# A change to a kernel

A Trainium2 kernel in Tile for eight cores. Each change is traced through the code before it is run; then its result is given, and at the end why.

## The inputs

From the reference program:

~~~python
D_MODEL = 1024
BATCH = 1
SEQ = 256
DEPTH = 2
HEAD_DIM = 64
MOBA_HEADS = 4
MOBA_BLOCK = 256
MOBA_TOPK = 3
SWA_Q_HEADS = 4
SWA_KV_HEADS = 2
SWA_WINDOW = 128
DIFF_HEADS = 4
DIFF_V_DIM = 2 * HEAD_DIM
A_Q = MOBA_HEADS * HEAD_DIM
B_Q = SWA_Q_HEADS * HEAD_DIM
B_KV = SWA_KV_HEADS * HEAD_DIM
C_QK = DIFF_HEADS * 2 * HEAD_DIM
C_V = DIFF_HEADS * DIFF_V_DIM
N_BRANCH = 3
SPLIT_SIZES = (A_Q, A_Q, A_Q, B_Q, B_KV, B_KV, C_QK, C_QK, C_V, N_BRANCH * D_MODEL)
IN_COLS = A_Q * 3 + B_Q + 2 * B_KV + 2 * C_QK + C_V + N_BRANCH * D_MODEL
D_FF = 2816
FFN_HALF = 0.5
ROPE_THETA = 10000.0
Q_BLOCK = 128
EPS = 1e-6
NEG = -1e30
kernel_name = "hybrid_moba_swa_diff_macaron"
_drawn_inputs = setup_float32
def setup_float32(seed: int = 0) -> dict:
    key = jax.random.key(0)
    ks = jax.random.split(key, 32)
    L, D, F, dh = DEPTH, D_MODEL, D_FF, HEAD_DIM
    def w(k, shape, fan_in):
        return jax.random.normal(k, shape, jnp.float32) * fan_in ** -0.5
    def gain(k, shape):
        return 1.0 + 0.02 * jax.random.normal(k, shape, jnp.float32)
    def small(k, shape, sc):
        return sc * jax.random.normal(k, shape, jnp.float32)
    return {
        "x": jax.random.normal(ks[0], (BATCH, SEQ, D), jnp.float32),
        "ffn1_norm": gain(ks[1], (L, D)),
        "ffn1_w_gate": w(ks[2], (L, D, F), D),
        "ffn1_w_up": w(ks[3], (L, D, F), D),
        "ffn1_w_down": w(ks[4], (L, F, D), F),
        "mix_norm": gain(ks[5], (L, D)),
        "w_in": w(ks[6], (L, D, IN_COLS), D),
        "moba_q_norm": gain(ks[7], (L, dh)),
        "moba_k_norm": gain(ks[8], (L, dh)),
        "swa_q_norm": gain(ks[9], (L, dh)),
        "swa_k_norm": gain(ks[10], (L, dh)),
        "swa_sinks": small(ks[11], (L, SWA_Q_HEADS), 0.5),
        "diff_q_norm": gain(ks[12], (L, dh)),
        "diff_k_norm": gain(ks[13], (L, dh)),
        "diff_lambda_q1": small(ks[14], (L, dh), 0.1),
        "diff_lambda_k1": small(ks[15], (L, dh), 0.1),
        "diff_lambda_q2": small(ks[16], (L, dh), 0.1),
        "diff_lambda_k2": small(ks[17], (L, dh), 0.1),
        "diff_subln": gain(ks[18], (L, DIFF_V_DIM)),
        "w_branch_a": w(ks[19], (L, A_Q, D), A_Q),
        "w_branch_b": w(ks[20], (L, B_Q, D), B_Q),
        "w_branch_c": w(ks[21], (L, C_V, D), C_V),
        "w_out": w(ks[22], (L, D, D), D),
        "ffn2_norm": gain(ks[23], (L, D)),
        "ffn2_w_gate": w(ks[24], (L, D, F), D),
        "ffn2_w_up": w(ks[25], (L, D, F), D),
        "ffn2_w_down": w(ks[26], (L, F, D), F),
    }
def setup_float32(seed=0):
    import zlib
    import numpy as np
    out = dict(_drawn_inputs(seed))
    spreads = {}
    factors = {'ffn1_norm': 3.959,
     'moba_q_norm': 8.0,
     'moba_k_norm': 8.0,
     'swa_q_norm': 8.0,
     'swa_k_norm': 8.0,
     'swa_sinks': 200.0,
     'diff_q_norm': 5.961,
     'diff_k_norm': 5.378,
     'diff_subln': 14.348,
     'ffn2_norm': 5.393}
    for name, (base, spread) in spreads.items():
        noise = np.random.default_rng([zlib.crc32(name.encode()), seed]).standard_normal(out[name].shape)
        drawn = base * np.exp(spread * noise) if base else spread * noise
        out[name] = __import__('jax').numpy.asarray(drawn.astype(out[name].dtype))
    for name, factor in factors.items():
        out[name] = (out[name] * factor).astype(out[name].dtype)
    return out
def setup_inputs():
    return {k: jnp.asarray(v).astype(jnp.bfloat16) for k, v in setup_float32(0).items()}
~~~

## The kernel

This version passes the check below. Parts that the changes do not touch are left out, as marked.

~~~python
import math
import numpy as np
from concourse import mybir
import concourse.bass as bass
A = mybir.ActivationFunctionType
OP = mybir.AluOpType
AX = mybir.AxisListType
F32, F16, BF, I32 = mybir.dt.float32, mybir.dt.float16, mybir.dt.bfloat16, mybir.dt.int32
G = [list(range(8))]
CORES = ("core_a", "core_b", "hbm")
MAGIC = 1597463007.0
def input_shard_spec():
    s = {}
    for f in ("ffn1", "ffn2"):
        s[f + "_w_gate"] = (None, None, CORES)
        s[f + "_w_up"] = (None, None, CORES)
        s[f + "_w_down"] = (None, CORES, None)
    for b in "abc":
        s["w_branch_" + b] = (None, None, CORES)
    s["w_out"] = (None, CORES, None)
    return s
def _constants():
# ... lines 23 to 36 left out
    for c in range(8):
# ... lines 38 to 46 left out
        for h in range(2):
            qa = h * 128 + q
            ok = (k <= qa) & ((qa - k < 128) if swa else True)
            mask[c, :, h, 0] = np.where(ok, 0.0, -1e30)
            qc = h * 128 + par * 64 + (q % 64)
            mask[c, :, h, 1] = np.where(k <= qc, 0.0, -1e30)
    return uni, per, mask.reshape(8, 128, 1024)
class Step:
    def __init__(self, eng, cost, deps, fn, lat, t0):
        self.eng, self.cost, self.fn, self.lat, self.t0 = eng, cost, fn, lat, t0
        self.deps = [d for d in deps if d is not None]
        self.users = []
        self.half = 0
class Order:
    def __init__(self):
        self.steps = []
    def add(self, eng, cost, deps, fn, lat=0.14, t0=0.0):
        s = Step(eng, cost, deps, fn, lat, t0)
        for d in s.deps:
            d.users.append(s)
        s.n = len(self.steps)
        self.steps.append(s)
        return s
    def place(self, prio):
        left = [len(s.deps) for s in self.steps]
        at = [s.t0 for s in self.steps]
        ready = {s for s in self.steps if not s.deps}
        free, seq = {}, []
        while ready:
            first = min(max(at[s.n], free.get(s.eng, 0.0)) for s in ready)
            s = max((s for s in ready if max(at[s.n], free.get(s.eng, 0.0)) <= first + 1e-9),
                    key=lambda s: (-at[s.n] if s.eng == "DMA" else prio[s.n]))
            end = first + s.cost
            free[s.eng] = end
            seq.append((first, s))
            ready.remove(s)
            for u in s.users:
                left[u.n] -= 1
                at[u.n] = max(at[u.n], end + s.lat)
                if left[u.n] == 0:
                    ready.add(u)
        assert len(seq) == len(self.steps)
        return max(t + s.cost for t, s in seq), seq
    def emit(self, tries):
        rank = np.zeros(len(self.steps))
        for s in reversed(self.steps):
            rank[s.n] = s.cost + s.lat + max([rank[u.n] for u in s.users], default=0.0)
        half = np.array([s.half for s in self.steps], dtype=float)
        rng = np.random.RandomState(0)
        best = None
        for b in (0.0, 4.0, -4.0, 10.0, -10.0, 30.0, -30.0):
            r = self.place(rank + b * half)
            if best is None or r[0] < best[0]:
                best, prio = r, rank + b * half
        for i in range(tries):
            p = prio + rng.randn(len(rank)) * (rng.rand(len(rank)) < 0.05) * 8.0
            r = self.place(p)
            if r[0] <= best[0]:
                best, prio = r, p
        for t, s in best[1]:
            s.start = t
            s.fn()
        return best[0]
def kernel(tc, ins, outs):
    nc = tc.nc
    out = outs[0]
    V, S, GP, PE, SY = nc.vector, nc.scalar, nc.gpsimd, nc.tensor, nc.sync
    uni_np, per_np, mask_np = _constants()
    uni_d = nc.inline_tensor(uni_np, name="c_uni")
    per_d = nc.inline_tensor(per_np, name="c_per")
    idb_d = nc.inline_tensor(np.eye(128).astype(mybir.dt.np(BF)), name="c_idb")
    mask_d = nc.inline_tensor(mask_np.astype(mybir.dt.np(BF)), name="c_mask")
    pid = SY.partition_id()
    S.preload_act_table_set("natural_log_exp_and_others")
    x = ins["x"]
    pool = tc.sbuf_pool(name="w", bufs=1)
    w1 = tc.sbuf_pool(name="w1", bufs=1)
    psum = tc.psum_pool(name="ps", bufs=1)
    with pool as pool, w1 as w1, psum as psum:
        def bank(n):
            return psum.tile([128, 512], F32, name="bank" + n, tag="bank" + n)
        def st(shape, dt, name):
            return pool.tile(shape, dt, name=name)
        idb = st([128, 128], BF, "idb")
        uni = st([128, 384], F32, "uni")
        per = st([128, 80], F32, "per")
        xo = st([32, 1024], BF, "xo")
        grow = st([50, 128], BF, "grow")
        S.dma_start(out=idb[:], in_=idb_d[:, :])
        for h in range(2):
            SY.dma_start(out=xo[h * 16:(h + 1) * 16, :], in_=x[0, bass.ds(pid * 16 + h * 128, 16), :])
        for i, n in enumerate(["ffn1_norm", "mix_norm", "ffn2_norm"]):
            S.dma_start(out=grow[i * 16:(i + 1) * 16, :], in_=ins[n][:, :].rearrange("l (c p) -> (l c) p", p=128))
        S.dma_start(out=grow[48:50, :], in_=ins["diff_subln"][:, :])
        W = [dict(), dict()]
        issued = []
        FLY = 3
        od = Order()
        pieces = {}
        def wload(out, in_, key, kb, fly=FLY):
            d = SY.dma_start(out=out, in_=in_)
            n = len(issued)
            if n >= fly:
                tc.add_manual_dep(d.ins, issued[-fly][0].ins.name,
                                  mybir.DependencyInfo(mybir.DependencyClass.Sync, mybir.DependencyReason.DATA),
                                  reason="weight loads in flight")
            s = od.add("DMA", kb * 0.388 if kb > 0 else -kb * 0.728, [issued[-fly][1]] if n >= fly else [], lambda: None,
                       lat=1.6, t0=3.0 + 0.4 * n)
            issued.append((d, s))
            pieces.setdefault(key, []).append(s)
        def load_ffn(l, f):
            w = W[l][f] = dict(
                g=st([128, 8, 384], BF, f"wg{l}{f}"),
                u=st([128, 8, 384], BF, f"wu{l}{f}"),
                d=st([128, 3, 1024], BF, f"wd{l}{f}"),
            )
            gd = ins[f + "_w_gate"][l].rearrange("(c p) n -> p c n", p=128)
            ud = ins[f + "_w_up"][l].rearrange("(c p) n -> p c n", p=128)
            dd = ins[f + "_w_down"][l]
            GP.memset(w["g"][:, :, 352:384], 0.0)
            GP.memset(w["u"][:, :, 352:384], 0.0)
            for m, src in (("g", gd), ("u", ud)):
                for a in (0, 4):
# ... lines 170 to 173 left out
        def load_mix(l):
            w = W[l]
            w["qkv"] = st([128, 8, 576], BF, f"wqkv{l}")
            w["gate"] = st([128, 8, 3, 128], BF, f"wgate{l}")
            w["bab"] = st([64, 8, 128], BF, f"wbab{l}")
            w["bc"] = st([128, 4, 128], BF, f"wbc{l}")
            w["out"] = st([128, 1024], BF, f"wo{l}")
            wi = ins["w_in"][l].rearrange("(c p) n -> p c n", p=128)
            hd = pid // 2
# ... lines 183 to 220 left out
        ones = st([128, 128], BF, "ones")
# ... lines 222 to 227 left out
        S.activation(out=gT[:], in_=gps[:, 0:50], func=A.Copy)
# ... lines 229 to 238 left out
        gsub = st([128, 2], F32, "gsub")
        CG, SG, coef, sinkc = {}, {}, [], []
        def small_tables():
            V.tensor_copy(out=idt[:], in_=idb[:])
            for l in range(2):
                V.tensor_scalar(out=gsub[:, l:l + 1], in0=gT[:, 48 + l:49 + l], scalar1=0.2 + 0.6 * math.exp(-0.3 * l), scalar2=None, op0=OP.mult)
            V.tensor_copy(out=sel16[:], in_=per[:, 0:64])
        def rope_tables(l):
            sflag, mflag = per[:, 64:65], per[:, 65:66]
            g6 = w1.tile([128, 6, 64], F32, name=f"g6_{l}", tag="g6")
            for d, s in ((0, 4), (1, 4), (2, 5), (3, 5)):
                GP.tensor_copy(out=g6[:, d], in_=gb[:, s, l])
            g6t = w1.tile([128, 2, 64], F32, name=f"g6t{l}", tag="g6t")
            for d, m, s in ((4, 0, 2), (5, 1, 3)):
                GP.tensor_scalar(out=g6[:, d], in0=gb[:, s, l], scalar1=sflag, scalar2=None, op0=OP.mult)
                GP.tensor_scalar(out=g6t[:, d - 4], in0=gb[:, m, l], scalar1=mflag, scalar2=None, op0=OP.mult)
            GP.tensor_tensor(out=g6[:, 4:6], in0=g6[:, 4:6], in1=g6t[:], op=OP.add)
            for h in range(2):
                cg = CG[l, h] = st([128, 6, 2, 32], F16 if l else F32, f"cg{l}{h}")
                sg = SG[l, h] = st([128, 6, 2, 32], F16 if l else F32, f"sg{l}{h}")
                cos = uni[:, 128 + h * 64:128 + h * 64 + 32]
                sin = (uni[:, 320 + h * 32:352 + h * 32], uni[:, 128 + h * 64 + 32:128 + h * 64 + 64])
                g4 = g6[:].rearrange("p g (a d) -> p g a d", a=2)
                for a in range(2):
                    GP.tensor_tensor(out=cg[:, :, a], in0=g4[:, :, a], in1=cos.unsqueeze(1).to_broadcast([128, 6, 32]), op=OP.mult)
                    GP.tensor_tensor(out=sg[:, :, a], in0=g4[:, :, 1 - a], in1=sin[a].unsqueeze(1).to_broadcast([128, 6, 32]), op=OP.mult)
        def scalars(l):
            li = 0.8 - 0.6 * math.exp(-0.3 * l)
            lp = w1.tile([128, 2, 64], F32, name=f"lp{l}", tag="lp")
            ls = st([128, 2], F32, f"ls{l}")
            for i in range(2):
                V.tensor_tensor(out=lp[:, i], in0=lb[:, 2 * i, l], in1=lb[:, 2 * i + 1, l], op=OP.mult)
            V.tensor_reduce(out=ls[:], in_=lp[:], axis=AX.X, op=OP.add)
            S.activation(out=ls[:], in_=ls[:], func=A.Exp)
            cf = st([128, 1], F32, f"cf{l}")
            V.scalar_tensor_tensor(out=cf[:], in0=ls[:, 0:1], scalar=li, in1=ls[:, 1:2], op0=OP.add, op1=OP.subtract)
            V.scalar_tensor_tensor(out=cf[:], in0=cf[:], scalar=per[:, 67:68], in1=per[:, 66:67], op0=OP.mult, op1=OP.add)
            coef.append(cf)
            s4 = st([128, 4], F32, f"s4{l}")
            sv = st([128, 1], F32, f"sv{l}")
            sb = st([128, 1], BF, f"sb{l}")
            V.tensor_tensor(out=s4[:], in0=sk[:, l], in1=per[:, 68:72], op=OP.mult)
            V.tensor_reduce(out=sv[:], in_=s4[:], axis=AX.X, op=OP.add)
            V.tensor_scalar(out=sb[:], in0=sv[:], scalar1=8.0, scalar2=per[:, 72:73], op0=OP.mult, op1=OP.add)
            sinkc.append(sb)
        PEe, AC, DV, PO = "PE", "ACT", "DVE", "POOL"
        def act(n):
            return 0.095 + 0.00083 * n
        def dve(n):
            return 0.065 + 0.00104 * n
        class Half:
            def __init__(self, h):
                self.h = h
                self.readers = {b: [] for b in "ABCD"}
                self.x = []
                self.T = {}
            def add(self, eng, cost, deps, fn, lat=0.14, t0=0.0):
                s = od.add(eng, cost, deps, fn, lat, t0)
                s.half = self.h
                return s
            def bank(self, b):
                return bank(f"{self.h}{b}")
            def tile(self, shape, dt, name, tag=None):
                return w1.tile(shape, dt, name=f"{name}_{self.h}", tag=f"{tag or name}_{self.h}")
        def gather(H, sends, dst_shapes, dts):
            h = H.h
            dsts = [w1.tile([s[0], 8, s[1]], dt, name=f"ag{i}_{h}", tag=f"ag{i}_{h}") for i, (s, dt) in enumerate(zip(dst_shapes, dts))]
            with tc.collective(replica_groups=G, shared_outs=[d[:] for d in dsts], sems=1, stream=f"s{h}") as cc:
                (recv,) = cc.sems
                inc = 0
                for d, s in zip(dsts, sends):
                    inc += cc.remote_dma_broadcast_einops(d[:], s, remote_sem=recv, repeat="R p f -> S p R f")
                cc.wait_inc(recv, inc, acquire=[d[:] for d in dsts])
            return dsts
        def alltoall(H, send, F, dt):
            dst = w1.tile([128, 8, F], dt, name=f"aa{H.h}", tag=f"aa{H.h}")
            with tc.collective(replica_groups=G, shared_outs=[dst[:]], sems=1, stream=f"s{H.h}") as cc:
                (recv,) = cc.sems
                inc = cc.remote_dma_broadcast_einops(dst[:], send, remote_sem=recv, rearrange="R p S f -> S p R f")
                cc.wait_inc(recv, inc, acquire=[dst[:]])
            return dst
        def exchange(H, size, deps, fn):
            p = H.add(PO, 0.3, deps, fn, lat=0.3)
            return H.add("DMA", size, [p], lambda: None, lat=0.45)
        def add_rsqrt(H, src, shape, scale, tag, dep, key):
            n = int(np.prod(shape[1:]))
            def ln():
                y = H.T[key] = H.tile(shape, F32, "ry" + tag)
                S.activation(out=y[:], in_=src(), func=A.Ln, scale=scale, bias=eps[:])
            def ex():
                y = H.T[key]
                S.activation(out=y[:], in_=y[:], func=A.Exp, scale=-0.5)
            a = H.add(AC, act(n), [dep], ln)
            return a, H.add(AC, act(n), [a], ex)
        def add_norm(H, l, ni, hl, tmaj):
            h, T = H.h, H.T
            def sq():
                t = T["sq"] = H.tile([128, 8, 16], BF, "sq")
                S.activation(out=t[:], in_=xT[h][:], func=A.Square)
            def xg():
                t = T["xg"] = H.tile([128, 8, 16], F32, "xg")
                gcol = gT[:, ni * 16 + l * 8: ni * 16 + l * 8 + 8]
                V.tensor_tensor(out=t[:], in0=xT[h][:], in1=gcol.unsqueeze(2).to_broadcast([128, 8, 16]), op=OP.mult)
            def ss():
                sp = T["sp"] = H.bank("B")
                for c in range(8):
                    PE.matmul(sp[:, 0:16], lhsT=ones[:], rhs=T["sq"][:, c, :], start=(c == 0), stop=(c == 7))
            a = H.add(AC, act(128), H.x, sq, t0=5.0 + 0.7 * h)
            b = H.add(DV, dve(128), H.x, xg, t0=5.0 + 0.7 * h)
            c = H.add(PEe, 0.25, [a] + H.readers["B"], ss)
            d, e = add_rsqrt(H, lambda: T["sp"][:, 0:16], [128, 16], 1.0 / 1024, "n", c, "rn")
            H.readers["B"] = [d]
            shp = [128, 16, 8] if tmaj else [128, 8, 16]
            ct = (lambda t: t[:].rearrange("p t c -> p c t")) if tmaj else (lambda t: t[:])
            def scale():
                rb = T["rn"][:].unsqueeze(1).to_broadcast([128, 8, 16])
                hi = T["hi"] = H.tile(shp, F16, "xhi")
                if not hl:
                    V.tensor_tensor(out=ct(hi), in0=T["xg"][:], in1=rb, op=OP.mult)
                    T["sends"] = [hi]
                    return
                xn = H.tile([128, 8, 16], F32, "xn", "qsq")
                lo = H.tile(shp, F16, "xlo")
                V.tensor_tensor(out=xn[:], in0=T["xg"][:], in1=rb, op=OP.mult)
                V.tensor_copy(out=ct(hi), in_=xn[:])
                V.tensor_tensor(out=ct(lo), in0=xn[:], in1=ct(hi), op=OP.subtract)
                T["sends"] = [hi, lo]
            def send():
                n = len(T["sends"])
                d = gather(H, [s[:].rearrange("p a b -> p (a b)") for s in T["sends"]], [(128, 128)] * n, [F16] * n)
                if tmaj:
                    T["xs"] = [t[:].rearrange("p r (t c) -> p (r t) c", c=8) for t in d]
                else:
                    T["xs"] = [t[:].rearrange("p r (c t) -> p r c t", c=8) for t in d]
            f = H.add(DV, dve(128) * (3 if hl else 1), [b, e], scale)
            return exchange(H, 0.73 * (2 if hl else 1), [f], send)
        def add_residual(H, lhs, rhs, KT, coef, hp, deps, banks):
            h, T = H.h, H.T
            dt = F32 if hp else F16
            def down(half):
                def f():
                    ps = T["dn", half] = H.bank(banks[half])
                    for cc_ in range(4):
                        c = half * 4 + cc_
                        for k in range(KT):
                            PE.matmul(ps[:, cc_ * 128:(cc_ + 1) * 128], lhsT=lhs(k, c), rhs=rhs(k), start=(k == 0), stop=(k == KT - 1))
                return f
            def evac(eng, half, lo, n):
                def f():
                    if half == 0:
                        T["send"] = w1.tile([128, 8, 8, 16], dt, name=f"send{h}", tag=f"send{h}")
                    sv = T["send"][:].rearrange("p r c t -> p c r t")[:, half * 4 + lo:half * 4 + lo + n]
                    pv = T["dn", half][:, lo * 128:(lo + n) * 128].rearrange("p (c r t) -> p c r t", c=n, r=8)
                    if eng == AC:
                        S.activation(out=sv, in_=pv, func=A.Copy)
                    else:
                        V.tensor_copy(out=sv, in_=pv)
                return f
            d0 = H.add(PEe, 0.068 * 4 * KT, deps + H.readers[banks[0]], down(0))
            d1 = H.add(PEe, 0.068 * 4 * KT, [d0] + deps + H.readers[banks[1]], down(1))
            e0 = H.add(AC, act(512), [d0], evac(AC, 0, 0, 4))
            e1 = H.add(DV, dve(256), [d1, e0], evac(DV, 1, 0, 2), lat=0.05)
            e2 = H.add(AC, act(256), [d1, e0], evac(AC, 1, 2, 2))
            H.readers[banks[0]], H.readers[banks[1]] = [e0], [e1, e2]
            def send():
                T["aa"] = alltoall(H, T["send"][:].rearrange("p r c t -> p r (c t)"), 128, dt)
            x = exchange(H, 1.46 if hp else 0.73, [e0, e1, e2], send)
            if hp:
                def red():
                    r = T["red"] = H.tile([128, 128], F32, "red", "qk")
                    V.tensor_reduce(out=r[:], in_=T["aa"][:].rearrange("p s f -> p f s"), axis=AX.X, op=OP.add)
                r = H.add(DV, dve(1024), [x], red)
            else:
                def red():
                    rp = T["red"] = H.bank("A")
                    for s in range(8):
                        PE.matmul(rp[:, 0:128], lhsT=idt[:], rhs=T["aa"][:, s, :], start=(s == 0), stop=(s == 7))
                r = H.add(PEe, 0.068 * 8, [x] + H.readers["A"], red)
            def upd():
                xf = xT[h][:].rearrange("p c t -> p (c t)")
                V.scalar_tensor_tensor(out=xf, in0=T["red"][:, 0:128], scalar=coef, in1=xf, op0=OP.mult, op1=OP.add)
            u = H.add(DV, dve(128), [r] + H.x, upd)
            if not hp:
                H.readers["A"] = [u]
            H.x = [u]
        def add_sigmoid(H, z, n, tag, dep, gate_mult):
            T = H.T
            def clamp():
                T["z" + tag] = H.tile([128, n], F32, "z" + tag, {"f0": "qt1", "f1": "qsq"}.get(tag))
                V.tensor_scalar(out=T["z" + tag][:], in0=z(), scalar1=-60.0, scalar2=None, op0=OP.max)
            def e1():
                T["s" + tag] = H.tile([128, n], F32, "s" + tag, {"f0": "qt2", "f1": "sg"}.get(tag))
                S.activation(out=T["s" + tag][:], in_=T["z" + tag][:], func=A.Exp, scale=-1.0)
            def ln():
                S.activation(out=T["s" + tag][:], in_=T["s" + tag][:], func=A.Ln, bias=1.0)
            def e2():
                S.activation(out=T["s" + tag][:], in_=T["s" + tag][:], func=A.Exp, scale=-1.0)
            def mul():
                V.tensor_tensor(out=T["s" + tag][:], in0=T["z" + tag][:], in1=T["s" + tag][:], op=OP.mult)
            c = H.add(DV, dve(n), [dep], clamp)
            s = c
# ... lines 440 to 444 left out
        def add_ffn(H, l, f, hl, hp):
            T = H.T
# ... lines 447 to 449 left out
            def proj(m, j, first):
                def fn():
                    xs = T["xs"]
                    if first:
                        T["p" + m] = H.bank("A" if m == "g" else "B")
                    o = T["p" + m][:, j * 128:(j + 1) * 128].rearrange("p (r t) -> p r t", r=8)
                    k, tot = 0, 8 * len(xs)
                    for c in range(8):
                        for xx in xs:
                            PE.matmul(o, lhsT=w[m][:, c, j * 128:(j + 1) * 128], rhs=xx[:, :, c, :], start=(k == 0), stop=(k == tot - 1))
                            k += 1
                return fn
            mm = 0.068 * 8 * nx
            P = {}
# ... lines 464 to 470 left out
            def hm(o, n, tag):
                def fn():
                    T["h" + tag] = H.tile([128, n], F16, "h" + tag, {"f0": "qk"}.get(tag))
                    V.tensor_tensor(out=T["h" + tag][:], in0=T["s" + tag][:], in1=T["pu"][:, o:o + n], op=OP.mult)
                return fn
# ... lines 476 to 478 left out
            K = [128, 128, 96]
            def rhs(k):
                t = T["hf0"][:, k * 128:(k + 1) * 128] if k < 2 else T["hf1"][:]
                return t[:K[k], :]
            add_residual(H, lambda k, c: w["d"][:K[k], k, c * 128:(c + 1) * 128], rhs, 3, 0.5, hp, [h01, h2] + pieces[l, f, "d"], "CD")
        def add_qkv(H, l, hp, kv):
# ... lines 485 to 490 left out
            def pq():
                t = T["pq"] = H.bank("A")
                xs = T["xs"]
                k, tot = 0, 8 * len(xs)
                for c in range(8):
                    for xx in xs:
                        PE.matmul(t[:, 0:384], lhsT=xx[:, :, c], rhs=w["qkv"][:, c, 0:384], start=(k == 0), stop=(k == tot - 1))
                        k += 1
            def pv():
                t = T["pv"] = H.bank("B")
                for c in range(8):
                    PE.matmul(t[:, 0:192], lhsT=T["xs"][0][:, :, c], rhs=w["qkv"][:, c, 384:576], start=(c == 0), stop=(c == 7))
            def pg():
                t = T["pgate"] = H.bank("C")
                for i in range(3):
                    for c in range(8):
                        PE.matmul(t[:, i * 128:(i + 1) * 128], lhsT=w["gate"][:, c, i, :], rhs=T["xs"][0][:, :, c], start=(c == 0), stop=(c == 7))
            def vcopy():
                S.activation(out=kv["v"][h][:], in_=T["pv"][:, 0:192], func=A.Copy)
            def sq():
                t = T["qsq"] = H.tile([128, 6, 64], F32, "qsq")
                S.activation(out=t[:], in_=T["pq"][:, 0:384].rearrange("p (g d) -> p g d", g=6), func=A.Square)
            def ssum():
                t = T["qss"] = H.tile([128, 6], F32, "qss")
                V.tensor_reduce(out=t[:], in_=T["qsq"][:], axis=AX.X, op=OP.add)
            def q6():
                return T["pq"][:, 0:384].rearrange("p (g a d) -> p g a d", g=6, a=2)
            def t1():
                t = T["qt1"] = H.tile([128, 6, 2, 32], d2, f"qt1{l}", "qt1")
                V.tensor_tensor(out=t[:], in0=q6(), in1=CG[l, h][:], op=OP.mult)
            def t2(a):
                def f():
                    if a == 0:
                        T["qt2"] = H.tile([128, 6, 2, 32], d2, f"qt2{l}", "qt2")
                    V.tensor_tensor(out=T["qt2"][:, :, a], in0=q6()[:, :, 1 - a], in1=SG[l, h][:, :, a], op=OP.mult)
                return f
            def radd():
                V.tensor_tensor(out=T["qt1"][:], in0=T["qt1"][:], in1=T["qt2"][:], op=OP.add)
            def qscale():
                t = T["qk"] = H.tile([128, 384], dt, f"qk{l}", "qk")
                V.tensor_tensor(out=t[:].rearrange("p (g d) -> p g d", g=6), in0=T["qt1"][:].rearrange("p g a d -> p g (a d)"),
                                in1=T["rq"][:].unsqueeze(2).to_broadcast([128, 6, 64]), op=OP.mult)
            def trans(kind):
                def f():
                    qk = T["qk"]
                    if kind == 0:
                        t = T["pt0"] = H.bank("D")
                        PE.matmul(t[0:64, 192:320], lhsT=qk[:, 256:320], rhs=ident[dt], start=True, stop=True)
                        PE.matmul(t[0:64, 320:448], lhsT=qk[:, 320:384], rhs=ident[dt], start=True, stop=True)
                    else:
                        t = T["pt0"]
                        PE.matmul(t[:, 0:64], lhsT=qk[:, 0:128], rhs=sel[dt], start=True, stop=True)
                        PE.matmul(t[:, 64:192], lhsT=qk[:, 128:256], rhs=ident[dt], start=True, stop=True)
                return f
            def qT(k):
                def f():
                    pt = T["pt0"]
                    if k == 0:
                        T["qT"] = H.tile([128, 192], dt, f"qT{l}", "qT")
                        V.tensor_copy(out=T["qT"][0:64, 64:192], in_=pt[0:64, 192:320])
                    elif k == 1:
                        S.activation(out=kv["kab"][:, h * 128:(h + 1) * 128], in_=pt[0:64, 320:448], func=A.Copy)
                    elif k == 2:
                        V.tensor_copy(out=T["qT"][:, 0:64], in_=pt[:, 0:64])
                    else:
                        S.activation(out=kv["kc"][:, h * 128:(h + 1) * 128], in_=pt[:, 64:192], func=A.Copy)
                return f
            R = H.readers
# ... lines 559 to 584 left out
        def add_attn(H, l, hp, kv, q0, q1):
            T, h, R = H.T, H.h, H.readers
            K = (h + 1) * 128
# ... lines 588 to 590 left out
            def s_ab():
                t = T["sab"] = H.bank("A")
                PE.matmul(t[:, 0:K], lhsT=T["qT"][0:64, 64:192], rhs=kab[:, 0:K], start=True, stop=False)
                PE.matmul(t[:, 0:K], lhsT=idb[:], rhs=maskb[:, h, 0, 0:K], start=False, stop=True)
                PE.matmul(t[:, K:K + 1], lhsT=idb[:], rhs=sinkc[l][:], start=True, stop=True)
            def s_d():
                t = T["sd"] = H.bank("B")
                for m in range(2):
                    sl = slice(64 * m, 64 * m + 64)
                    PE.matmul(t[sl, 0:K], lhsT=T["qT"][sl, 0:64], rhs=kc[sl, 0:K], start=True, stop=False, skip_group_check=True)
                PE.matmul(t[:, 0:K], lhsT=idb[:], rhs=maskb[:, h, 1, 0:K], start=False, stop=True, skip_group_check=True)
            def smax(i):
                def f():
                    t = T["st", i] = H.tile([128, 4], F32, f"st{i}")
                    V.tensor_reduce(out=t[:, 0:1], in_=T[("sab", "sd")[i]][:, 0:K + 1 - i], axis=AX.X, op=OP.max)
                return f
            def sneg(i):
                def f():
                    t = T["st", i]
                    V.tensor_scalar(out=t[:, 1:2], in0=t[:, 0:1], scalar1=-0.125, scalar2=None, op0=OP.mult)
                return f
            def sexp(i):
                def f():
                    t = T["st", i]
                    p = T["P", i] = H.tile([128, 257 - i], F16, f"P{i}", f"qt{i + 1}")
                    S.activation(out=p[:, 0:K + 1 - i], in_=T[("sab", "sd")[i]][:, 0:K + 1 - i], func=A.Exp, scale=0.125, bias=t[:, 1:2], accum_out=t[:, 2:3])
                return f
            def srec(i):
                def f():
                    t = T["st", i]
                    V.reciprocal(out=t[:, 3:4], in_=t[:, 2:3])
                return f
            def diag(i):
                def f():
                    d = T["D", i] = H.tile([128, 64 if i else 128], F16, f"D{i}")
                    if i:
                        V.tensor_scalar(out=d[:], in0=uni[:, 256:320], scalar1=T["st", i][:, 3:4], scalar2=coef[l][:], op0=OP.mult, op1=OP.mult)
                    else:
                        V.tensor_scalar(out=d[:], in0=uni[:, 0:128], scalar1=T["st", i][:, 3:4], scalar2=None, op0=OP.mult)
                return f
            def ptr(i):
                w = 64 if i else 128
                def f():
                    t = T["pa", i] = H.bank("CD"[1 - i])
                    for kt in range(h + 1):
                        PE.matmul(t[:, kt * w:kt * w + w], lhsT=T["P", i][:, kt * 128:kt * 128 + 128], rhs=T["D", i][:], start=True, stop=True)
                return f
            def acopy(i):
                n = (64 if i else 128) * (h + 1)
                def f():
                    t = T["aT", i] = H.tile([128, 128 if i else 256], F16, f"aT{i}", None if i else "qsq")
                    if i:
                        V.tensor_copy(out=t[:, 0:n], in_=T["pa", i][:, 0:n])
                    else:
                        S.activation(out=t[:, 0:n], in_=T["pa", i][:, 0:n], func=A.Copy)
                return f
            def av(i):
                def f():
                    t = T["po", i] = H.bank("AB"[i])
                    for kt in range(h + 1):
                        if i:
                            PE.matmul(t[:, 0:64], lhsT=vs[kt][:, 64:192], rhs=T["aT", 1][:, kt * 64:kt * 64 + 64], start=(kt == 0), stop=(kt == h))
                        else:
                            PE.matmul(t[0:64, 0:128], lhsT=vs[kt][:, 0:64], rhs=T["aT", 0][:, kt * 128:kt * 128 + 128], start=(kt == 0), stop=(kt == h))
                return f
            sab = H.add(PEe, (0.05 + 0.00045 * K) * (f32 + 1), [q0] + [k["kab"] for k in ks] + R["A"] + [kv["scal"]], s_ab)
            sd = H.add(PEe, (0.05 + 0.00045 * K) * (2 * f32 + 1), [q1] + [k["kc"] for k in ks] + R["B"], s_d)
            av_ = []
            for i, s, b in ((0, sab, "D"), (1, sd, "C")):
                mx = H.add(DV, dve(K), [s], smax(i))
                ng = H.add(DV, 0.07, [mx], sneg(i))
                ex = H.add(AC, act(K) + 0.09, [ng], sexp(i))
                R["AB"[i]] = [mx, ex]
                rc = H.add(DV, 0.08, [ex], srec(i))
                dg = H.add(DV, dve(64 if i else 128), [rc], diag(i))
                pt = H.add(PEe, 0.08 * (h + 1), [dg, ex] + R[b], ptr(i))
                n = (64 if i else 128) * (h + 1)
                cp = H.add(DV if i else AC, dve(n) if i else act(n), [pt], acopy(i))
                R[b] = [cp]
                av_.append(H.add(PEe, 0.08 * (h + 1), [cp] + [k["v"] for k in ks] + R["AB"[i]], av(i)))
            def oabc():
                t = T["oab"] = H.tile([64, 128], F16, "oab")
                S.activation(out=t[:], in_=T["po", 0][0:64, 0:128], func=A.Copy)
            def osq():
                t = T["osq"] = H.tile([128, 64], BF, "osq")
                S.activation(out=t[:], in_=T["po", 1][:, 0:64], func=A.Square)
            def oss():
                t = T["pss"] = H.bank("C")
                PE.matmul(t[:, 0:64], lhsT=ones[:], rhs=T["osq"][:], start=True, stop=True)
            def ocs():
                t = T["oc"] = H.tile([128, 64], F16, "oc")
                V.scalar_tensor_tensor(out=t[:], in0=T["po", 1][:, 0:64], scalar=gsub[:, l:l + 1], in1=T["ro"][:], op0=OP.mult, op1=OP.mult)
            o1 = H.add(AC, act(128), [av_[0]], oabc)
            R["A"] = [o1]
            o2 = H.add(AC, act(64), [av_[1]], osq)
            o3 = H.add(PEe, 0.1, [o2] + R["C"], oss)
            o4, o5 = add_rsqrt(H, lambda: T["pss"][:, 0:64], [128, 64], 1.0 / 128, "o", o3, "ro")
            R["C"] = [o4]
            o6 = H.add(DV, dve(64), [o5], ocs)
            R["B"] = [o6]
            def send():
                T["od"] = gather(H, [T["oc"][:], T["oab"][:]], [(128, 64), (64, 128)], [F16, F16])
            return exchange(H, 0.73, [o1, o6], send)
        def add_merge(H, l, ag, gs):
            T, R = H.T, H.readers
            w = W[l]
            def py():
                oc, oab = T["od"]
                t = T["py"] = H.bank("C")
                for i in range(2):
                    for r in range(4):
                        PE.matmul(t[:, i * 128:(i + 1) * 128], lhsT=w["bab"][:, i * 4 + r, :], rhs=oab[:, i * 4 + r, :], start=(r == 0), stop=(r == 3))
                for r in range(4):
                    PE.matmul(t[:, 256:384].rearrange("p (a t) -> p a t", a=2), lhsT=w["bc"][:, r, :], rhs=oc[:, 2 * r:2 * r + 2, :], start=(r == 0), stop=(r == 3))
            def mul():
                t = T["gm"] = H.tile([128, 384], F16, "gm", "zg")
                V.tensor_tensor(out=t[:], in0=T["sg"][:], in1=T["py"][:, 0:384], op=OP.mult)
            def add1():
                t = T["gm"]
                V.tensor_tensor(out=t[:, 0:128], in0=t[:, 0:128], in1=t[:, 128:256], op=OP.add)
            def add2():
                t = T["gm"]
                m = T["mg"] = H.tile([128, 128], F16, "mg")
                V.tensor_tensor(out=m[:], in0=t[:, 0:128], in1=t[:, 256:384], op=OP.add)
            p = H.add(PEe, 0.068 * 12, [ag] + pieces[l, "mix", "br"] + R["C"], py)
            a = H.add(DV, dve(384), [p, gs], mul)
            R["C"] = [a]
            b = H.add(DV, 0.14, [a], add1)
            c = H.add(DV, 0.14, [b], add2)
            add_residual(H, lambda k, c: w["out"][:, c * 128:(c + 1) * 128], lambda k: T["mg"][:], 1, 1.0, False, [c] + pieces[l, "mix", "out"], "AB")
        def add_out(H):
            T, h, R = H.T, H.h, H.readers
            def ob():
                t = T["ob"] = H.tile([128, 128], BF, "ob")
                V.tensor_copy(out=t[:], in_=xT[h][:].rearrange("p c t -> p (c t)"))
            def send():
                (T["fin"],) = gather(H, [T["ob"][:]], [(128, 128)], [BF])
            def shuf(i):
                def f():
                    if i == 0:
                        T["ot"] = w1.tile([128, 8, 128], BF, name=f"ot{h}", tag=f"aa{h}")
                    sl = slice(i * 4, i * 4 + 4)
                    src = T["fin"][:].rearrange("p r (c t) -> p c r t", c=8)[:, sl]
                    dst = T["ot"][:].rearrange("p c (r t) -> p c r t", t=16)[:, sl]
                    if i == 0:
                        V.tensor_copy(out=dst, in_=src)
                    else:
                        S.activation(out=dst, in_=src, func=A.Copy)
                return f
            def tr(i):
                def f():
                    t = T["pf", i] = H.bank("CD"[i])
                    for c in range(4):
                        PE.matmul(t[:, c * 128:(c + 1) * 128], lhsT=T["ot"][:, i * 4 + c, :], rhs=idb[:], start=True, stop=True)
                return f
            def ev(i):
                def f():
                    if i == 0:
                        T["of"] = w1.tile([128, 1024], BF, name=f"of{h}", tag=f"send{h}")
                    o = T["of"][:, i * 512:(i + 1) * 512]
                    if i:
                        V.tensor_copy(out=o, in_=T["pf", i][:])
                    else:
                        S.activation(out=o, in_=T["pf", i][:], func=A.Copy)
                    SY.dma_start(out=out[0, h * 128:(h + 1) * 128, i * 512:(i + 1) * 512], in_=o)
                return f
            a = H.add(DV, dve(128), H.x, ob)
            x = exchange(H, 0.73, [a], send)
            s0 = H.add(DV, dve(512), [x], shuf(0))
            s1 = H.add(AC, act(512), [x, s0], shuf(1))
            t0 = H.add(PEe, 0.3, [s0] + R["C"], tr(0))
            t1 = H.add(PEe, 0.3, [s1] + R["D"], tr(1))
            H.add(AC, act(512), [t0], ev(0), lat=2.0)
            H.add(DV, dve(512), [t1, t0], ev(1), lat=2.0)
        halves = [Half(h) for h in range(2)]
        H0 = halves[0]
        tb = []
        d = None
        for l in range(2):
            a = H0.add("GP", 9.0 if l == 0 else 7.0, [d or smalls], (lambda l: lambda: rope_tables(l))(l))
            b = H0.add(DV, 1.6, [smalls], (lambda l: lambda: (small_tables() if l == 0 else None, scalars(l)))(l), lat=0.5)
            d = a
            tb.append((a, b))
        for l in range(2):
            hp = l == 0
            dt = F32 if hp else F16
            for H in halves:
                add_ffn(H, l, "ffn1", hp, hp)
            kv = dict(kc=st([128, 256], dt, f"kc{l}"), kab=st([64, 256], dt, f"kab{l}"),
                      v=[st([128, 192], F16, f"v{l}{h}") for h in range(2)], steps=[None, None], tables=tb[l][0], scal=tb[l][1])
            for H in halves:
                q0, q1, gs = add_qkv(H, l, hp, kv)
                ag = add_attn(H, l, hp, kv, q0, q1)
                add_merge(H, l, ag, gs)
            for H in halves:
                add_ffn(H, l, "ffn2", False, False)
        for H in halves:
            add_out(H)
        E_ = mybir.EngineType
        with tc.manual_schedule(engines={E_.PE, E_.Activation, E_.DVE}):
            print("EST", od.emit(60))
~~~

## The check

Each version is built for the chip and then run in the instruction-level simulator with its race detector on. The run must end, and the outputs must be finite and agree with the reference within bounds. A version can fail by a data race, a semaphore race, a deadlock, NaN or inf, wrong values, a read of memory that it has not written, or a refusal by the build. The simulator fills memory that was never written with NaN and refuses most reads of bytes that still belong to an earlier tile. Tile gives a tile its slot at its first write; tiles of one tag take their slots in the order in which the code first writes them, while other ready work may be reordered; a deadlock over slots is found when the kernel is built. The race detector takes semaphore waits and drains, with what follows from them, as order. Queue order serves between TensorE's matmuls and transposes, except in the row-tile case below; on another engine it does not order a compute instruction's write after an earlier compute instruction's read, whatever the distance. It also counts as data races, when nothing orders them, two engines on one PSUM bank and 32-partition quadrant, reads included; two matmuls from different row tiles of one tiling mode into one bank and quadrant; and two Pool instructions in which different Q7 cores both read or both write the same 16 partitions, the cores being counted from each operand's start partition. A wait on an engine's compute instruction covers its earlier compute instructions. Most reads of SBUF or PSUM bytes last written under another tensor's name are refused, padding included.

## Change 1, to the kernel above

~~~diff
--- before.py
+++ after.py
@@ -87,7 +87,7 @@
                     ready.add(u)
         assert len(seq) == len(self.steps)
         return max(t + s.cost for t, s in seq), seq
-    def emit(self, tries):
+    def emit(self, tries, warm):
         rank = np.zeros(len(self.steps))
         for s in reversed(self.steps):
             rank[s.n] = s.cost + s.lat + max([rank[u.n] for u in s.users], default=0.0)
@@ -103,8 +103,13 @@
             r = self.place(p)
             if r[0] <= best[0]:
                 best, prio = r, p
+        end = 0.5
         for t, s in best[1]:
             s.start = t
+            if s.eng == "PE":
+                for i in range(int((t - end - 0.4) / 0.107)):
+                    warm()
+                end = t + s.cost
             s.fn()
         return best[0]
 def kernel(tc, ins, outs):
@@ -123,7 +128,10 @@
     w1 = tc.sbuf_pool(name="w1", bufs=1)
     psum = tc.psum_pool(name="ps", bufs=1)
     with pool as pool, w1 as w1, psum as psum:
+        bank0a = psum.tile([128, 512], F32, name="bank0A")
         def bank(n):
+            if n == "0A":
+                return bank0a[:, 0:384]
             return psum.tile([128, 512], F32, name="bank" + n, tag="bank" + n)
         def st(shape, dt, name):
             return pool.tile(shape, dt, name=name)
@@ -300,16 +308,14 @@
                 return bank(f"{self.h}{b}")
             def tile(self, shape, dt, name, tag=None):
                 return w1.tile(shape, dt, name=f"{name}_{self.h}", tag=f"{tag or name}_{self.h}")
-        def gather(H, sends, dst_shapes, dts):
+        def gather(H, send, shape, dt):
             h = H.h
-            dsts = [w1.tile([s[0], 8, s[1]], dt, name=f"ag{i}_{h}", tag=f"ag{i}_{h}") for i, (s, dt) in enumerate(zip(dst_shapes, dts))]
-            with tc.collective(replica_groups=G, shared_outs=[d[:] for d in dsts], sems=1, stream=f"s{h}") as cc:
+            dst = w1.tile([shape[0], 8, shape[1]], dt, name=f"ag_{h}", tag=f"ag_{h}")
+            with tc.collective(replica_groups=G, shared_outs=[dst[:]], sems=1, stream=f"s{h}") as cc:
                 (recv,) = cc.sems
-                inc = 0
-                for d, s in zip(dsts, sends):
-                    inc += cc.remote_dma_broadcast_einops(d[:], s, remote_sem=recv, repeat="R p f -> S p R f")
-                cc.wait_inc(recv, inc, acquire=[d[:] for d in dsts])
-            return dsts
+                inc = cc.remote_dma_broadcast_einops(dst[:], send, remote_sem=recv, repeat="R p f -> S p R f")
+                cc.wait_inc(recv, inc, acquire=[dst[:]])
+            return dst
         def alltoall(H, send, F, dt):
             dst = w1.tile([128, 8, F], dt, name=f"aa{H.h}", tag=f"aa{H.h}")
             with tc.collective(replica_groups=G, shared_outs=[dst[:]], sems=1, stream=f"s{H.h}") as cc:
@@ -348,30 +354,33 @@
             c = H.add(PEe, 0.25, [a] + H.readers["B"], ss)
             d, e = add_rsqrt(H, lambda: T["sp"][:, 0:16], [128, 16], 1.0 / 1024, "n", c, "rn")
             H.readers["B"] = [d]
-            shp = [128, 16, 8] if tmaj else [128, 8, 16]
-            ct = (lambda t: t[:].rearrange("p t c -> p c t")) if tmaj else (lambda t: t[:])
+            nx = 2 if hl else 1
             def scale():
                 rb = T["rn"][:].unsqueeze(1).to_broadcast([128, 8, 16])
-                hi = T["hi"] = H.tile(shp, F16, "xhi")
+                if tmaj:
+                    t = T["snd"] = H.tile([128, 16, 8, nx], F16, f"xs{nx}t", f"xs{nx}")
+                    parts = [t[:, :, :, k].rearrange("p t c -> p c t") for k in range(nx)]
+                else:
+                    t = T["snd"] = H.tile([128, nx, 8, 16], F16, f"xs{nx}", f"xs{nx}")
+                    parts = [t[:, k] for k in range(nx)]
                 if not hl:
-                    V.tensor_tensor(out=ct(hi), in0=T["xg"][:], in1=rb, op=OP.mult)
-                    T["sends"] = [hi]
+                    V.tensor_tensor(out=parts[0], in0=T["xg"][:], in1=rb, op=OP.mult)
                     return
                 xn = H.tile([128, 8, 16], F32, "xn", "qsq")
-                lo = H.tile(shp, F16, "xlo")
                 V.tensor_tensor(out=xn[:], in0=T["xg"][:], in1=rb, op=OP.mult)
-                V.tensor_copy(out=ct(hi), in_=xn[:])
-                V.tensor_tensor(out=ct(lo), in0=xn[:], in1=ct(hi), op=OP.subtract)
-                T["sends"] = [hi, lo]
+                V.tensor_copy(out=parts[0], in_=xn[:])
+                V.tensor_tensor(out=parts[1], in0=xn[:], in1=parts[0], op=OP.subtract)
             def send():
-                n = len(T["sends"])
-                d = gather(H, [s[:].rearrange("p a b -> p (a b)") for s in T["sends"]], [(128, 128)] * n, [F16] * n)
+                t = T["snd"][:].rearrange("p a b c -> p (a b c)")
+                d = gather(H, t, [128, 128 * nx], F16)[:]
                 if tmaj:
-                    T["xs"] = [t[:].rearrange("p r (t c) -> p (r t) c", c=8) for t in d]
+                    v = d.rearrange("p r (t c k) -> p (r t) c k", c=8, k=nx)
+                    T["xs"] = [v[:, :, :, k] for k in range(nx)]
                 else:
-                    T["xs"] = [t[:].rearrange("p r (c t) -> p r c t", c=8) for t in d]
+                    v = d.rearrange("p r (k c t) -> p k r c t", c=8, k=nx)
+                    T["xs"] = [v[:, k] for k in range(nx)]
             f = H.add(DV, dve(128) * (3 if hl else 1), [b, e], scale)
-            return exchange(H, 0.73 * (2 if hl else 1), [f], send)
+            return exchange(H, 0.73 * nx, [f], send)
         def add_residual(H, lhs, rhs, KT, coef, hp, deps, banks):
             h, T = H.h, H.T
             dt = F32 if hp else F16
@@ -669,8 +678,7 @@
                 R[b] = [cp]
                 av_.append(H.add(PEe, 0.08 * (h + 1), [cp] + [k["v"] for k in ks] + R["AB"[i]], av(i)))
             def oabc():
-                t = T["oab"] = H.tile([64, 128], F16, "oab")
-                S.activation(out=t[:], in_=T["po", 0][0:64, 0:128], func=A.Copy)
+                S.activation(out=osend[h][0:64, 64:192], in_=T["po", 0][0:64, 0:128], func=A.Copy)
             def osq():
                 t = T["osq"] = H.tile([128, 64], BF, "osq")
                 S.activation(out=t[:], in_=T["po", 1][:, 0:64], func=A.Square)
@@ -678,8 +686,7 @@
                 t = T["pss"] = H.bank("C")
                 PE.matmul(t[:, 0:64], lhsT=ones[:], rhs=T["osq"][:], start=True, stop=True)
             def ocs():
-                t = T["oc"] = H.tile([128, 64], F16, "oc")
-                V.scalar_tensor_tensor(out=t[:], in0=T["po", 1][:, 0:64], scalar=gsub[:, l:l + 1], in1=T["ro"][:], op0=OP.mult, op1=OP.mult)
+                V.scalar_tensor_tensor(out=osend[h][:, 0:64], in0=T["po", 1][:, 0:64], scalar=gsub[:, l:l + 1], in1=T["ro"][:], op0=OP.mult, op1=OP.mult)
             o1 = H.add(AC, act(128), [av_[0]], oabc)
             R["A"] = [o1]
             o2 = H.add(AC, act(64), [av_[1]], osq)
@@ -689,14 +696,14 @@
             o6 = H.add(DV, dve(64), [o5], ocs)
             R["B"] = [o6]
             def send():
-                T["od"] = gather(H, [T["oc"][:], T["oab"][:]], [(128, 64), (64, 128)], [F16, F16])
-            return exchange(H, 0.73, [o1, o6], send)
+                T["od"] = gather(H, osend[h][:], [128, 192], F16)
+            return exchange(H, 0.55, [o1, o6], send)
         def add_merge(H, l, ag, gs):
             T, R = H.T, H.readers
             w = W[l]
             def py():
-                oc, oab = T["od"]
-                t = T["py"] = H.bank("C")
+                oc, oab = T["od"][:, :, 0:64], T["od"][0:64, :, 64:192]
+                t = T["py"] = H.bank("A")
                 for i in range(2):
                     for r in range(4):
                         PE.matmul(t[:, i * 128:(i + 1) * 128], lhsT=w["bab"][:, i * 4 + r, :], rhs=oab[:, i * 4 + r, :], start=(r == 0), stop=(r == 3))
@@ -712,19 +719,19 @@
                 t = T["gm"]
                 m = T["mg"] = H.tile([128, 128], F16, "mg")
                 V.tensor_tensor(out=m[:], in0=t[:, 0:128], in1=t[:, 256:384], op=OP.add)
-            p = H.add(PEe, 0.068 * 12, [ag] + pieces[l, "mix", "br"] + R["C"], py)
+            p = H.add(PEe, 0.068 * 12, [ag] + pieces[l, "mix", "br"] + R["A"], py)
             a = H.add(DV, dve(384), [p, gs], mul)
-            R["C"] = [a]
+            R["A"] = [a]
             b = H.add(DV, 0.14, [a], add1)
             c = H.add(DV, 0.14, [b], add2)
-            add_residual(H, lambda k, c: w["out"][:, c * 128:(c + 1) * 128], lambda k: T["mg"][:], 1, 1.0, False, [c] + pieces[l, "mix", "out"], "AB")
+            add_residual(H, lambda k, c: w["out"][:, c * 128:(c + 1) * 128], lambda k: T["mg"][:], 1, 1.0, False, [c] + pieces[l, "mix", "out"], "CD")
         def add_out(H):
             T, h, R = H.T, H.h, H.readers
             def ob():
                 t = T["ob"] = H.tile([128, 128], BF, "ob")
                 V.tensor_copy(out=t[:], in_=xT[h][:].rearrange("p c t -> p (c t)"))
             def send():
-                (T["fin"],) = gather(H, [T["ob"][:]], [(128, 128)], [BF])
+                T["fin"] = gather(H, T["ob"][:], [128, 128], BF)
             def shuf(i):
                 def f():
                     if i == 0:
@@ -763,6 +770,11 @@
             H.add(AC, act(512), [t0], ev(0), lat=2.0)
             H.add(DV, dve(512), [t1, t0], ev(1), lat=2.0)
         halves = [Half(h) for h in range(2)]
+        osend = [st([128, 192], F16, f"osend{h}") for h in range(2)]
+        for h in range(2):
+            GP.memset(osend[h][64:128, 64:192], 0.0)
+        def warm():
+            PE.matmul(bank0a[:, 384:512], lhsT=ones[:], rhs=ones[:], start=True, stop=True)
         H0 = halves[0]
         tb = []
         d = None
@@ -788,4 +800,4 @@
             add_out(H)
         E_ = mybir.EngineType
         with tc.manual_schedule(engines={E_.PE, E_.Activation, E_.DVE}):
-            print("EST", od.emit(60))
+            print("EST", od.emit(60, warm)); print("XCH", [(round(s.start,1),s.half) for s in sorted(od.steps,key=lambda s:s.start) if s.eng=="DMA" and s.lat==0.45])
~~~

### Trace

1. Hunks in order.
 - `emit(self, tries, warm)`: new argument. Before each PE step, `int((t - end - 0.4) / 0.107)` calls to `warm()`.
 - `bank0a`: one permanent PSUM tile. `bank("0A")` returns `bank0a[:, 0:384]`; the other seven banks stay tagged.
 - `gather`: one destination with tag `ag_{h}`, replacing `ag0`/`ag1`.
 - `add_norm`: hi and lo packed into one tile, tag `xs1` or `xs2`; new views for `T["xs"]`.
 - `oabc`, `ocs`: write the persistent `osend[h]` [128,192], columns 64:192 and 0:64.
 - attention `send`, `py`: one gather of 192 columns; `py` moves from bank C to bank A.
 - merge residual: banks "AB" become "CD". `fin`: single gather.
 - `osend` tiles, `GP.memset(osend[h][64:128, 64:192], 0.0)`, and `warm` into `bank0a[:, 384:512]`.
 - final call with `warm`, and a print.

2. Do all users of bank 0A fit in 384 columns? `proj` writes j=0,1,2, so the last is 256:384. `pq` writes 0:384. `s_ab` for half 0 has K=128 and ends at column 129. `av(0)` writes 0:128, `red` 0:128, `py` 256:384 at the last. The merge residual writes `cc_*128` up to 512, and that one left A for "CD". Seven tags plus `bank0a` make 8 banks of 2 KiB, exactly PSUM. The setup uses of `bank` are left out.

3. Can a warm matmul break an accumulation? The Trainium skill's PSUM page says a `first_mm` matmul clears the bits of the whole bank, leaving data alone. `warm` has `start=True` on bank 0A, so an open group there would lose its sum. Emission runs `warm()` only between `s.fn()` calls. In `proj`, k runs 0 to tot-1 in one call (tot=16 with two parts); `pq`, `red`, `s_ab`, `av` and `py` also close their groups within one call. No printed group is open across steps, so only bits of finished groups are cleared.

4. Does a warm matmul collide with a reader of bank 0A? Example: `sexp(0)` on ACT reads columns 0:129 while PE wants 384:512, same bank and quadrants. Both are accesses to the one tensor `bank0a`, and Tile serializes two engines on one bank within a tensor, in whichever order the code issues them. Readers emitted earlier make the warm matmul wait; later ones wait for it. All edges follow program order, so no cycle arises. `ones` is already an operand of `ss`, and lhsT/rhs are [128,128] BF on SBUF: legal. Row tiles: the first matmul of `s_ab` and the first part of `py` use rows 0:64, the other printed ones all 128 rows; no second 64-row tile at partition 64 enters bank 0A.

5. Trip count: with `end = 0.5` and a first PE step at t=5.3, int(4.4/0.107)=41 matmuls. A middle gap of 1.0 gives 5. A negative difference gives an empty range. Every step gets `s.start`, so the final print is defined.

6. Packing in `add_norm`, nx=2. Time-major: tile [128,16,8,2], flattened index t*16+c*2+k, 256 columns. Receiver: `"p r (t c k) -> p (r t) c k"`; r stride 256 equals 16*16, so (r t) merges. `v[:, :, :, 0]` is hi, and `xx[:, :, c]` is 128 tokens with stride 16. Other layout: tile [128,2,8,16], index k*128+c*16+t; receiver `"p r (k c t) -> p k r c t"` agrees. For nx=1 the same views hold with k=0. Values are unchanged, and `parts[1] = xn - parts[0]` keeps its order after the copy.

7. Slot `ag_h`: the largest tile is 8*256*2 = 4096 bytes, the sum of the old 2048+2048. Could the attention gather need the slot while `pg` still has to read `T["xs"][0]`? `ptr(1)` takes `R["C"]`, and `pg` writes bank C; its registration is in the left-out part of `add_qkv`. The old `ag0` had the same two occupants, so this packing introduces no new overlap there. The last reader of `od` is `py`, which the next norm reaches through the residual. No new slot cycle is visible.

8. Attention packing: `oc` = columns 0:64 of [128,8,192]; `oc[:, 2*r:2*r+2, :]` is [128,2,64] against output (a=2, t=64). `oab` = partitions 0:64, columns 64:192. The send reads all of [128,192]: columns 0:64 from `ocs`, partitions 0:64 of 64:192 from `oabc`, the remainder from the Pool memset. So no byte is unwritten. The second layer's writes to `osend` follow the first layer's send by tracked dependencies.

9. Banks: `py` waits on `R["A"]=[o1]`, then `R["A"]=[a]`, and `red` waits on that. The residual waits on `R["C"]=[o4]` and `R["D"]=[cp]`. All bank users keep a reader edge.

10. Added Pool instructions and their neighbours. `GP.memset(osend[h][64:128, 64:192], 0.0)` starts at partition 64. Counted from the operand's start, core 0 writes partitions 64–79, core 1 80–95, core 2 96–111 and core 3 112–127. Other printed Pool instructions start at partition 0: `GP.memset(w["g"][:, :, 352:384], 0.0)` and, in `rope_tables`, `GP.tensor_copy(out=g6[:, d], in_=gb[:, s, l])`. There core 4 writes 64–79, and cores 5 to 7 the rest. Different cores write the same 16 partitions, which is the pair the check counts, stated by partitions and with reads included rather than by bytes.

11. Does anything order that pair? The Trainium skill's GPSIMD page says consecutive Pool instructions are not a barrier between Q7 cores, and asks for a wait on the producer's semaphore when one reads partitions that a different core wrote. `osend` shares no bytes with `g6`, `gb` or `w["u"]`, so no data dependency links them. The `rope_tables` copy needs `gb`, which does not depend on `osend`. The first data dependency on the memset comes from the send, much later. The two new memsets agree with each other, both starting at 64. Whether the builder adds a wait for core overlap alone is not shown by any printed line.

12. Space: `osend` replaces `oc` and `oab` at 384 bytes a half; `xs1`+`xs2` take 768 bytes against 512. Growth is small and the total cannot be formed.

13. Weighing: packing, banks, slots and warm matmuls close by steps 2 to 9. The remaining fault is step 10: a Pool write at partition 64 beside full-height Pool writes without a wait. Met early in the run, it would be reported as a data race. The doubt is whether a builder-made wait separates them. The forecast is a data race, with a pass as the close alternative.

Verdict before the run: it fails with a data race (chance of passing: 45 in 100).

### Result

The version passed the check.

## Why change 1 passed

A near version deadlocked:

~~~text
concourse.bass_interp.DeadlockException: Deadlock detected!
Tile bank0A_406 (needed by I-407, InstMatmult from kernel.py::466) is waiting for a slot of tag 'bank0A' (without tag= or offset=, a tile's tag is its name) of pool 'ps' (bufs=1); all of that tag's slots are held by bank0A_106.
If the tiles on a line above must be live at the same time, raise bufs= for their tag or give some of them another tag.
Core 0, ins I-408, InstMatmult from kernel.py::466 deadlocked waiting for instruction I-407, InstMatmult from kernel.py::466 to start in instruction I-408
[cut]
~~~

From that version to this one:

~~~diff
--- before.py
+++ after.py
@@ -131,5 +131,7 @@
         bank0a = psum.tile([128, 512], F32, name="bank0A")
         def bank(n):
-            return psum.tile([128, 384 if n[1] == "A" else 512], F32, name="bank" + n, tag="bank" + n)
+            if n == "0A":
+                return bank0a[:, 0:384]
+            return psum.tile([128, 512], F32, name="bank" + n, tag="bank" + n)
         def st(shape, dt, name):
             return pool.tile(shape, dt, name=name)
~~~

The near version broke over slot ownership of PSUM bank 0A. `bank0a = psum.tile([128, 512], F32, name="bank0A")` has no `tag=`, so its tag is its name, `bank0A`, in a pool with `bufs=1`. `warm()` writes `bank0a[:, 384:512]` all through `emit`, so the tile stays live until its last warm matmul.

In the near version `bank("0A")` still created a fresh tile under that tag. The message names the pair: `bank0A_406`, needed by `I-407`, waits for the slot held by `bank0A_106`. The likely cycle is that the release needs warm matmuls standing later in PE's order, behind `I-407`; the message does not name them. This is a slot deadlock, so that version gives no program.

`if n == "0A": return bank0a[:, 0:384]` ends it: users and warm matmuls share one tile, and no second tile asks for the slot. The tag rule comes from the message; the code supplies the two names.

Sharing the bank then holds for two reasons, beside Tile's serialization of two engines on one bank within a tensor (step 4). Printed users end by column 384 because the merge residual, which fills 512, moved to "CD". Each printed accumulation closes within one `s.fn()`, so the `start=True` of `warm`, which by the Trainium skill's PSUM page clears the whole bank's bits, meets no open group.

The trace in hindsight. Step 13 went wrong. Step 10's core count is right: from start 64, core 0 takes 64–79, and a full-height write gives those to core 4. The fault lies in the forecast drawn from it. Step 11 admits "Whether the builder adds a wait for core overlap alone is not shown by any printed line", yet step 13 forecasts a race. The missing wait was assumed. `manual_schedule` lists only PE, Activation and DVE, so the printed code does not fix which Pool instructions stand beside the memset.

The passing version still has these lines, and the detector reported nothing. What orders the pair is not shown, and the hazard itself is real on trn2; no chip run was made.

Step 2 counted "Seven tags plus `bank0a`" correctly, but did not ask whether `name="bank0A"` also claims the tag, the point on which the near version failed. Steps 3 and 4 close the shared bank properly. The trip counts in step 5 and the bytes in steps 7 and 12 recount correctly.

To carry over. When a change keeps one PSUM tile live for the whole kernel, compare its name (its default tag) with every tag still requested from that pool, and check that every former user now gets a view of that tile. A missing wait between Pool instructions should be shown before a race is forecast from it.
